# A change to a kernel

A Trainium2 kernel in Tile. Each change is traced through the code before it is run; then its result is given, and at the end why.

## The inputs

From the reference program:

~~~python
D_MODEL = 1024
BATCH = 1
SEQ = 256
DEPTH = 2
HEAD_DIM = 64
NSA_HEADS = 8
NSA_KV_GROUPS = 2
NSA_REP = NSA_HEADS // NSA_KV_GROUPS
CMP_LEN = 32
CMP_STRIDE = 16
CMP_HIDDEN = 128
SEL_BLOCK = 64
SEL_TOPK = 16
WINDOW = 512
MOBA_HEADS = 8
MOBA_BLOCK = 256
MOBA_TOPK = 3
Q_BLOCK = 128
D_FF = 2816
ROPE_THETA = 10000.0
EPS = 1e-6
NEG = -1e30
TINY = 1e-30
FORCE_BONUS = 1e4
NSA_WIDTH = NSA_HEADS * HEAD_DIM
NSA_KV_WIDTH = NSA_KV_GROUPS * HEAD_DIM
MOBA_WIDTH = MOBA_HEADS * HEAD_DIM
SPLIT_SIZES = (NSA_WIDTH, 3 * NSA_HEADS, NSA_KV_WIDTH, NSA_KV_WIDTH, NSA_KV_WIDTH, NSA_KV_WIDTH, NSA_KV_WIDTH, NSA_KV_WIDTH, MOBA_WIDTH, MOBA_WIDTH, MOBA_WIDTH, D_MODEL, D_MODEL)
IN_COLS = NSA_WIDTH + 3 * NSA_HEADS + 6 * NSA_KV_WIDTH + 3 * MOBA_WIDTH + 2 * D_MODEL
kernel_name = "hybrid_nsa_moba_macaron"
_drawn_inputs = setup_inputs
def setup_inputs(seed: int = 0) -> dict:
    key = jax.random.key(seed)
    ks = jax.random.split(key, 24)
    def w(k, shape, fan_in):
        return jax.random.normal(k, shape, jnp.float32) * (fan_in ** -0.5)
    def gain(k, shape):
        return 1.0 + 0.01 * jax.random.normal(k, shape, jnp.float32)
    L, Dm, F = DEPTH, D_MODEL, D_FF
    return {
        "x": jax.random.normal(ks[0], (BATCH, SEQ, Dm), jnp.float32),
        "ffn1_norm": gain(ks[1], (L, Dm)),
        "ffn1_wg": w(ks[2], (L, Dm, F), Dm),
        "ffn1_wu": w(ks[3], (L, Dm, F), Dm),
        "ffn1_wd": w(ks[4], (L, F, Dm), F),
        "mix_norm": gain(ks[5], (L, Dm)),
        "w_in": w(ks[6], (L, Dm, IN_COLS), Dm),
        "cmpk_pos": 0.1 * jax.random.normal(ks[7], (L, CMP_LEN, HEAD_DIM), jnp.float32),
        "cmpk_w1": w(ks[8], (L, CMP_LEN * HEAD_DIM, CMP_HIDDEN), CMP_LEN * HEAD_DIM),
        "cmpk_w2": w(ks[9], (L, CMP_HIDDEN, HEAD_DIM), CMP_HIDDEN),
        "cmpv_pos": 0.1 * jax.random.normal(ks[10], (L, CMP_LEN, HEAD_DIM), jnp.float32),
        "cmpv_w1": w(ks[11], (L, CMP_LEN * HEAD_DIM, CMP_HIDDEN), CMP_LEN * HEAD_DIM),
        "cmpv_w2": w(ks[12], (L, CMP_HIDDEN, HEAD_DIM), CMP_HIDDEN),
        "w_branch_nsa": w(ks[13], (L, NSA_WIDTH, Dm), NSA_WIDTH),
        "w_branch_moba": w(ks[14], (L, MOBA_WIDTH, Dm), MOBA_WIDTH),
        "w_out": w(ks[15], (L, Dm, Dm), Dm),
        "ffn2_norm": gain(ks[16], (L, Dm)),
        "ffn2_wg": w(ks[17], (L, Dm, F), Dm),
        "ffn2_wu": w(ks[18], (L, Dm, F), Dm),
        "ffn2_wd": w(ks[19], (L, F, Dm), F),
        "final_norm": gain(ks[20], (Dm,)),
    }
def setup_inputs(seed=0):
    import zlib
    import numpy as np
    out = dict(_drawn_inputs(seed))
    spreads = {}
    factors = {'ffn1_norm': 8.0,
     'mix_norm': 8.0,
     'cmpk_pos': 8.0,
     'ffn2_norm': 8.0,
     'final_norm': 34.802,
     'cmpv_pos': 8.0}
    for name, (base, spread) in spreads.items():
        noise = np.random.default_rng([zlib.crc32(name.encode()), seed]).standard_normal(out[name].shape)
        drawn = base * np.exp(spread * noise) if base else spread * noise
        out[name] = __import__('jax').numpy.asarray(drawn.astype(out[name].dtype))
    for name, factor in factors.items():
        out[name] = (out[name] * factor).astype(out[name].dtype)
    return out
~~~

## The kernel

This version passes the check below. Parts that the changes do not touch are left out, as marked.

~~~python
from contextlib import ExitStack
import numpy as np
import concourse.bass as bass
import concourse.tile as tile
from concourse import mybir
from concourse._compat import with_exitstack
F32 = mybir.dt.float32
F32R = mybir.dt.float32r
BF16 = mybir.dt.bfloat16
AF = mybir.ActivationFunctionType
OP = mybir.AluOpType
AX = mybir.AxisListType
S, D, L, F = 256, 1024, 2, 2816
HD, NH, G = 64, 8, 2
NT = S // 128
# ... lines 16 to 18 left out
NC_ = S // CMP_STRIDE - 1
EPS, NEG, TINY = 1e-6, -1e30, 1e-30
THETA = 10000.0
CONSTS = ("ident", "rope", "ropec", "cneg", "cok", "causal", "hmask", "sel")
# ... lines 23 to 30 left out
def constants():
# ... lines 32 to 37 left out
    t = np.arange(S)
    rope = table(t).reshape(NT, 128, 2 * HD).transpose(1, 0, 2)
    end = np.arange(NC_) * CMP_STRIDE + CMP_LEN - 1
    ropec = np.zeros((64, 2 * HD), f)
    for g in range(G):
        ropec[32 * g:32 * g + NC_] = table(end)
    ok = np.zeros((S, 16), bool)
    ok[:, :NC_] = end[None, :] <= t[:, None]
    ok = ok.reshape(NT, 128, 16).transpose(1, 0, 2)
    causal = np.where(np.arange(128)[None, :] <= np.arange(128)[:, None], f(0), f(NEG))
    hmask = (np.arange(128)[:, None] // 16 == np.arange(NH)[None, :]).astype(f)
    sel = np.zeros((2, 2, 32, 2, 32), f)
    for j in range(2):
        sel[j, :, np.arange(32), j, np.arange(32)] = 1
    sel = sel.reshape(128, 2, 32)
    return {
        "rope": np.ascontiguousarray(rope),
        "ropec": ropec,
        "cneg": np.ascontiguousarray(np.where(ok, f(0), f(NEG))),
        "cok": np.ascontiguousarray(ok.astype(f)),
        "causal": causal,
        "hmask": hmask,
        "sel": sel,
        "ident": np.eye(128, dtype=f),
    }
@with_exitstack
def hybrid_kernel(ctx: ExitStack, tc: tile.TileContext, T, out):
    nc = tc.nc
    PS = bass.MemoryType.PSUM
    const = ctx.enter_context(tc.tile_pool(name="const", bufs=1))
    wp = ctx.enter_context(tc.tile_pool(name="wp", bufs=1))
    p4 = ctx.enter_context(tc.tile_pool(name="p4", bufs=1))
    p2 = ctx.enter_context(tc.tile_pool(name="p2", bufs=1))
# ... lines 71 to 78 stand in the diff
        return p2.tile(shape, dt, name=name, tag="s2", bufs=7)
    def bank(tag, name, shape):
        return psum.tile(shape, F32, name=name, tag=tag)
    clock = [0]
    later = []
    side = {"gen": None, "need": None, "every": SIDE}
    flags = set()
# ... lines 86 to 93 stand in the diff
            return False
        try:
            side["need"] = next(side["gen"])
        except StopIteration:
            side["gen"] = None
        return True
# ... lines 100 to 105 stand in the diff
        nc.tensor.matmul(ps, x[1], w[0], start=False, stop=stop)
        tick()
    def tick():
        clock[0] += 1
        flush()
        split_tick()
        if clock[0] % side["every"] == 0:
            side_step()
    units, order, raws, done = [], {}, {}, {}
    def plan(key, src, shape):
        order[key] = len(units)
        units.append((src, shape))
    def plan_rows(key, w, r0, c0, k, n):
        plan(key, [w[r0:r0 + 128 * k, c0:c0 + n].rearrange("(k p) n -> p k n", p=128)], [128, k, n])
    for l in range(L):
        def plan_ffn(n):
            wg, wu, wd = T[f"ffn{n}_wg"], T[f"ffn{n}_wu"], T[f"ffn{n}_wd"]
            for f in range(F // 512):
                for nm, w in (("g", wg), ("u", wu)):
                    for h in range(2):
                        plan_rows((l, n, nm, f, h), w[l], 512 * h, 512 * f, 4, 512)
            for h in range(2):
                plan((l, n, "gu", h),
                     [w[l, 512 * h:512 * h + 512, F - 256:F].rearrange("(k p) n -> p k n", p=128) for w in (wg, wu)],
                     [128, 4, 2, 256])
            for f in range(NF):
                plan_rows((l, n, "d", f), wd[l], 256 * f, 0, 2, D)
        plan_ffn(1)
        for c0 in ORDER:
            if c0 is None:
# ... lines 136 to 139 left out
            for h in range(2):
                plan_rows((l, "in", c0, h), T["w_in"][l], 512 * h, c0, 4, WIDTH.get(c0, 512))
# ... lines 142 to 149 left out
    stream = {"loaded": 0, "hi": 0, "lo": 0, "low": 0, "last": 0}
    def load_to(n):
        while stream["loaded"] < min(n, len(units)):
            i = stream["loaded"]
            src, shape = units[i]
            raws[i] = wp.tile(shape, F32, name="raw", tag="raw", bufs=RAWS)
            h = shape[1] // 2
            for a in (slice(0, h), slice(h, 2 * h)) if i < 2 else (slice(0, 2 * h),):
                for j, s in enumerate(src):
                    if len(s.shape) == 4:
                        for q in range(2):
                            nc.sync.dma_start(raws[i][64 * q:64 * q + 64, a, j], s[q, :, a])
                    else:
                        nc.sync.dma_start(raws[i][:, a, j] if len(src) > 1 else raws[i][:, a], s[:, a])
            stream["loaded"] += 1
    parts, ends = [], []
    for i, (_, shape) in enumerate(units):
        step = max(1, shape[1] // (4 if i == 0 else 2))
        parts += [(i, slice(a, a + step)) for a in range(0, shape[1], step)]
        ends.append(len(parts))
    def split_hi():
        i, a = parts[stream["hi"]]
        if i not in done:
            load_to(i + 1)
            done[i] = [wp.tile(units[i][1], F32R, name=nm, tag=nm, bufs=BUFS) for nm in ("hi", "lo")]
        nc.scalar.copy(done[i][0][:, a], raws[i][:, a])
        stream["hi"] += 1
        stream["last"] = clock[0]
    def split_lo():
        i, a = parts[stream["lo"]]
        hi, lo = done[i]
        nc.vector.tensor_sub(lo[:, a], raws[i][:, a], hi[:, a].bitcast(F32))
        stream["lo"] += 1
        if stream["lo"] == ends[i]:
            del raws[i]
            load_to(i + 1 + RAWS)
    def split_tick():
        if clock[0] - stream["last"] < EVERY:
            return
        n = stream["hi"]
        if n < ends[min(stream["low"] + BUFS, len(units)) - 1]:
            split_hi()
        if stream["lo"] < n:
            split_lo()
    def get(*keys):
        stream["low"] = order[keys[0]]
        for k in keys:
            while stream["hi"] < ends[order[k]]:
                split_hi()
            while stream["lo"] < ends[order[k]]:
                split_lo()
        return [done[order[k]] for k in keys]
    x = const.tile([128, NT, D], F32, name="x")
    K = {}
    for nm in CONSTS:
        K[nm] = const.tile(list(T[nm].shape), F32, name="c_" + nm)
    ident = K["ident"]
    nc.sync.dma_start(ident, T["ident"])
    graw = const.tile([L * KD, len(NORMS), 128], F32, name="graw")
    for j, nm in enumerate(NORMS):
        nc.scalar.dma_start(graw[:, j], T[nm].rearrange("l (k p) -> (l k) p", p=128))
    xin = T["x"][0].rearrange("(t p) d -> p t d", p=128)
    for h in range(2):
        nc.sync.dma_start(x[:, :, 512 * h:512 * h + 512], xin[:, :, 512 * h:512 * h + 512])
        if h == 0:
            load_to(1)
    load_to(RAWS)
    for nm in CONSTS[1:]:
        nc.gpsimd.dma_start(K[nm], T[nm])
    gcol = const.tile([128, len(NORMS) * L, KD], F32, name="gcol")
    def gain_columns(j):
        n = L * KD
        p = bank("tr", "pG", [128, n])
        nc.tensor.transpose(p, graw[:, j], ident[:n, :n])
        nc.vector.tensor_copy(gcol[:, j * L:j * L + L].rearrange("p a k -> p (a k)"), p)
    hk = const.tile([128, 64], F32, name="hk")
# ... lines 226 to 233 stand in the diff
    spare = const.tile([128, 1], F32, name="spare")
    def more_constants():
        nc.vector.tensor_scalar(ropeq, K["rope"], HD ** -0.5, None, op0=OP.mult)
    class Norm:
        def __init__(self, i):
            self.g = gcol[:, i % 3 * L + i // 3] if i < 3 * L else None
            self.T = [None] * NT
            self.ss = [sm.tile([128, 3], F32, name=f"ss{t}", bufs=2) for t in range(NT)]
            self.v, self.r = [None] * NT, [None] * NT
            self.rh = [None] * NT
        def squares(self, t, c, n, i):
            sq = p2.tile([128, n], BF16, name="sq", tag="sq", bufs=1)
            nc.scalar.activation(sq, x[:, t, c:c + n], AF.Square, accum_out=self.ss[t][:, i:i + 1])
        def trans(self, t, h, wait=1):
            if h == 0:
                self.T[t] = [hTp("hT", [128, KD, 128], F32R) for _ in range(2)]
            hi, lo = self.T[t]
            p = bank("tr", "pT", [128, 4, 128])
            for k in range(4):
                f = 4 * h + k
                nc.tensor.transpose(p[:, k], x[:, t, 128 * f:128 * f + 128], ident)
            f = slice(4 * h, 4 * h + 4)
            xg = s2("xg", [128, 4, 128])
            nc.vector.tensor_mul(xg, p, self.g[:, f, None].to_broadcast([128, 4, 128]))
            nc.scalar.copy(hi[:, f], xg)
            defer(wait, lambda: nc.vector.tensor_sub(lo[:, f], xg, hi[:, f].bitcast(F32)))
        def root(self, t, n):
            v = sm.tile([128, 1], F32, name="v")
            nc.vector.tensor_scalar(v, self.ss[t][:, 0:1], 1.0 / D, EPS, op0=OP.mult, op1=OP.add)
            for i in range(1, n):
                nc.vector.scalar_tensor_tensor(v, self.ss[t][:, i:i + 1], 1.0 / D, v, op0=OP.mult, op1=OP.add)
# ... lines 265 to 267 left out
        def refine(self, t):
# ... lines 269 to 271 left out
            nc.vector.tensor_scalar(w, w, -0.5, 1.5, op0=OP.mult, op1=OP.add)
# ... lines 273 to 277 left out
    def transposes(pair, src):
        hi, lo = pair
        n = hi.shape[1]
        p = bank("tr", "pT", [128, n, 128])
        for k in range(n):
            nc.tensor.transpose(p[:, k], src[:, 128 * k:128 * k + 128], ident)
        nc.scalar.copy(hi, p)
        defer(1, lambda: nc.vector.tensor_sub(lo, p, hi.bitcast(F32)))
    def preload(func):
        nc.scalar.activation(spare, magic, func)
    def residual(nrm, t, h, ps, wait):
        xs = x[:, t, 512 * h:512 * h + 512]
        nc.vector.scalar_tensor_tensor(xs, ps, 0.5, xs, op0=OP.mult, op1=OP.add)
        defer(wait, lambda: nrm.trans(t, h))
        defer(wait + 1 if h else 2, lambda: nrm.squares(t, 512 * h, 512, h))
        if h == 1:
            defer(wait + 2, lambda: nrm.root(t, 2))
            defer(wait + 4, lambda: nrm.refine(t))
    def finish(nrm, g, y, t, h, ps):
        for i in range(h + 1):
            n = 512 // (h + 1)
            c = 512 * h + n * i
            xs = x[:, t, c:c + n]
            nc.vector.scalar_tensor_tensor(xs, ps[:, n * i:n * i + n], 0.5, xs, op0=OP.mult, op1=OP.add)
            nrm.squares(t, c, n, h + i)
        s = slice(512 * h, 512 * h + 512)
        if h == 1:
            nrm.root(t, 3)
        nc.vector.tensor_mul(y[:, s], x[:, t, s], g[:, s])
        if h == 1:
            nrm.refine(t)
            r = nrm.r[t]
            nc.vector.tensor_scalar(y[:, 0:512], y[:, 0:512], r, None, op0=OP.mult)
            nc.scalar.activation(y[:, s], y[:, s], AF.Copy, scale=r)
            for i, q in enumerate((nc.sync, nc.scalar)):
# ... lines 313 to 323 stand in the diff
                ps = [bank(f"a{t}", nm, [128, 512]) for t in range(NT)]
                steps = [(t, h) for t in range(NT) for h in range(2)] if f == 0 and nm == "g" and (l, n) != (0, 1) else \
                    [(t, h) for h in range(2) for t in range(NT)]
                for t, h in steps:
                    w = get(*((l, n, nm, f, i) for i in range(h if steps[1][1] == 0 else 0, h + 1)))[-1]
                    for k in range(4):
                        mm3(ps[t], nrm.lhs(4 * h + k, t), (w[0][:, k], w[1][:, k]), h == k == 0, h == 1 and k == 3)
                    if h == 0:
                        continue
                    if nm == "g":
                        nc.scalar.activation(sg[t], ps[t], AF.Silu, scale=nrm.r[t])
                    else:
# ... lines 336 to 341 stand in the diff
        for t in range(NT):
            ps = bank(f"a{t}", "gu", [128, 2, 256])
            for k in range(KD):
                wk = w[k // 4]
                mm3(ps, nrm.lhs(k, t), (wk[0][:, k % 4], wk[1][:, k % 4]), k == 0, k == KD - 1)
            sg = s2("sg", [128, 256])
            nc.scalar.activation(sg, ps[:, 0], AF.Silu, scale=nrm.r[t])
            nc.vector.scalar_tensor_tensor(sg, ps[:, 1], nrm.r[t], sg, op0=OP.mult, op1=OP.mult)
            act_T(hl, t, sg)
        nxt = Norm(3 * l + (1 if n == 1 else 3))
        if nxt.g is None:
            g = T["final_norm"]
            gfin = s4("gfin", [128, D])
            nc.sync.dma_start(gfin, bass.AP(tensor=g.tensor, offset=g.offset, ap=[[0, 128], [1, D]]))
            ys = [s4("y", [128, D]) for _ in range(NT)]
        else:
            preload(AF.Exp)
        TAIL = 2
        ps = [[bank(f"a{t}", "dn", [128, 512]) for _ in range(2)] for t in range(NT)]
        def some(f, t, h):
            w = get(*((l, n, "d", i) for i in range(min(f, NF - TAIL), f + 1)))[-1]
            s = slice(512 * h, 512 * h + 512)
            for c in range(2):
                lhs = [y[:, 128 * t:128 * t + 128] for y in actT[2 * f + c]]
                mm3(ps[t][h], lhs, (w[0][:, c, s], w[1][:, c, s]), f == c == 0, f == NF - 1 and c == 1)
        for f in range(NF - TAIL):
            for t in range(NT):
                for h in range(2):
                    some(f, t, h)
        for t in range(NT):
            for h in range(2):
                for f in range(NF - TAIL, NF):
                    some(f, t, h)
                if nxt.g is None:
# ... lines 376 to 383 stand in the diff
        t2 = s2("rt2", [128, n, HD])
# ... lines 385 to 395 stand in the diff
        for j, nm in enumerate(("cmpk", "cmpv")):
            w2[j] = sm.tile([128, HD], F32, name=f"w2{j}", bufs=1)
            praw[j] = sm.tile([16, 2, HD], F32, name=f"pos{j}", bufs=1)
            pos[j] = sm.tile([128, 16], F32, name=f"posT{j}", bufs=1)
        def load_small():
            for j, nm in enumerate(("cmpk", "cmpv")):
                nc.sync.dma_start(praw[j], T[nm + "_pos"][l].rearrange("(h l) d -> l h d", h=2))
                nc.sync.dma_start(w2[j], T[nm + "_w2"][l])
        def project(key, lhs, nk, n, cb):
            w = get(*(key + (h,) for h in range(nk // 4)))
            for t in range(NT):
                ps = bank("a0", "pr", [128, n])
                for k in range(nk):
                    wk = w[k // 4]
                    mm3(ps, lhs(k, t), (wk[0][:, k % 4], wk[1][:, k % 4]), k == 0, k == nk - 1)
# ... lines 411 to 433 stand in the diff
                transposes(pair, a[:, t].rearrange("p h d -> p (h d)"))
                if t == NT - 1:
                    flags.add((l, flag))
                yield None
        def scaled(name, o, coef):
            a = s2(name, [128, NH, HD])
            nc.vector.tensor_mul(a, o, coef[:, :, None].to_broadcast([128, NH, HD]))
            return a
        def weights_of(s, gt):
            c = sm.tile([128, NH], F32, name="cf")
# ... lines 444 to 450 stand in the diff
                pp = bank("tr", "pP", [128, 16])
                nc.tensor.transpose(pp, praw[j].rearrange("l h d -> l (h d)"), ident[:16, :16])
                nc.scalar.copy(pos[j], pp)
        vbd = [None]
        def compress():
            for j in range(2):
                p = bank("tr", "pK", [128, G, S])
                for g in range(G):
                    for t in range(NT):
                        nc.tensor.transpose(p[:, g, 128 * t:128 * t + 128],
                                            kcd[:, t, j, g].rearrange("p u d -> p (u d)"), ident)
                x2 = s2("x2", [128, 16, G, 16])
                pv = p.rearrange("p g (c i) -> p i g c", i=16)
                for h in range(2):
                    r = slice(64 * h, 64 * h + 64)
                    nc.vector.tensor_add(x2[r, :, :, 0:NC_], pv[r, :, :, h:h + NC_],
                                         pos[j][r, :, None, None].to_broadcast([64, 16, G, NC_]))
                for a in range(2):
                    src = x2[:, 8 * a:8 * a + 8, :, 0:NC_]
                    hi, lo = (X2[a][:, :, j, u, :, 0:NC_] for u in range(2))
                    nc.scalar.copy(hi, src)
# ... lines 472 to 477 stand in the diff
            for j in range(2):
                hp = bank("sc", "hp", [128, G, 16])
                nc.tensor.matmul(hp.rearrange("p g c -> p (g c)"), HH[:, j], K["sel"][:, j], start=True, stop=True)
                hp = hp[:, :, 0:NC_]
                hx.append(sm.tile([128, G, NC_], F32, name="hx", bufs=2))
                nc.scalar.copy(hx[j], hp)
                y = sm.tile([128, G, NC_], F32, name="hy", bufs=1)
                nc.vector.tensor_mul(y, hx[j], hx[j])
                nc.vector.tensor_scalar(y, y, 0.044715, 1.0, op0=OP.mult, op1=OP.add)
                nc.vector.tensor_mul(y, y, hx[j])
                th.append(sm.tile([128, G, NC_], F32, name="hth", bufs=2))
                nc.scalar.activation(th[j], y, AF.Tanh, scale=float(np.sqrt(2 / np.pi)))
                nc.vector.tensor_scalar(th[j], th[j], 0.5, 0.5, op0=OP.mult, op1=OP.add)
                if j == 0:
                    nc.vector.tensor_mul(hk.rearrange("p (g c) -> p g c", g=G)[:, :, 0:NC_], th[0], hx[0])
                else:
                    for g in range(G):
                        nc.vector.tensor_mul(hv[:, 4 * g:4 * g + 4, 0:NC_],
                                             th[1][:, g, None, :].to_broadcast([128, 4, NC_]),
                                             hx[1][:, g, None, :].to_broadcast([128, 4, NC_]))
                yield None
            cp = bank("sc", "cp", [64, HD])
            nc.tensor.matmul(cp, hk, w2[0], start=True, stop=True)
            t1 = sm.tile([64, HD], F32, name="ct1", bufs=1)
            nc.vector.tensor_mul(t1, cp, K["ropec"][:, 0:HD])
            t2 = sm.tile([64, HD], F32, name="ct2", bufs=1)
            for a, b in ((0, 32), (32, 0)):
                nc.vector.tensor_mul(t2[:, a:a + 32], cp[:, b:b + 32], K["ropec"][:, HD + a:HD + a + 32])
            kc2 = sm.tile([64, 2, HD], F32, name="kc2", bufs=1)
            nc.vector.tensor_add(kc2, t1[:, None, :].to_broadcast([64, 2, HD]), t2[:, None, :].to_broadcast([64, 2, HD]))
            cp = bank("sc", "cp", [128, HD])
            nc.tensor.matmul(cp, hv.rearrange("p h c -> p (h c)"), w2[1], start=True, stop=True)
            vbd[0] = p2.tile([128, NH, HD], F32, name="vbd", tag="vbd", bufs=1)
            nc.vector.tensor_mul(vbd[0], cp[:, None, :].to_broadcast([128, NH, HD]),
                                 K["hmask"][:, :, None].to_broadcast([128, NH, HD]))
# ... lines 513 to 521 stand in the diff
            w = get(*((l, "w1", a) for a in range(2)))
            ps = bank("a0", "hh", [128, 2, CMP_HIDDEN])
            for i in range(16):
                for u in range(2):
                    nc.tensor.matmul(ps, X2[i // 8][:, i % 8].rearrange("p j u g c -> p (j u g c)"), w[i // 8][u][:, i % 8],
                                     start=i == u == 0, stop=i == 15 and u == 1)
# ... lines 528 to 533 stand in the diff
            for i in range(len(S_) + 2):
                for d in range(3):
                    if 0 <= i - d < len(S_):
                        S_[i - d][d]()
                yield None
# ... lines 539 to 550 stand in the diff
                nc.scalar.activation(s, s, AF.Exp)
                nc.vector.tensor_mul(s, s, K["cok"][:, t, None, :].to_broadcast([128, NH, 16]))
                su = sm.tile([128, NH], F32, name="csu")
                nc.vector.tensor_reduce(su, s, axis=AX.X, op=OP.add)
                st["s"], st["c"] = s, weights_of(su, gate[:, t, :, 0])
            def s2_():
                pt = bank("tr", "cpt", [128, 128])
                nc.tensor.transpose(pt, st["s"].rearrange("p h c -> p (h c)"), ident)
                st["pT"] = sm.tile([128, 128], F32, name="cpT", bufs=2)
                nc.scalar.copy(st["pT"], pt)
            def s3():
                o = bank("a1", "co", [128, NH, HD])
# ... lines 563 to 592 stand in the diff
                    for i in range(per):
                        for c in range(nk):
# ... lines 595 to 642 stand in the diff
            for t in range(NT):
# ... lines 644 to 653 stand in the diff
            nc.vector.tensor_scalar(gate[:, t], gate[:, t], 0.5, 0.5, op0=OP.mult, op1=OP.add)
# ... lines 655 to 670 stand in the diff
                hidden()
            elif c0 >= C_GA:
                j, h = divmod(c0 - C_GA, 1024)
                if j not in gts:
                    gts[j] = [s4("gt", [128, D]) for _ in range(NT)]
                project_in(c0, lambda t, ps: nc.scalar.activation(gts[j][t][:, h:h + 512], ps, AF.Tanh, scale=nrm.rh[t]))
            elif c0 == C_G:
                project_in(c0, cb_g)
                positions()
                flags.add((l, "G"))
# ... lines 681 to 692 stand in the diff
                                                                  AF.Copy, scale=nrm.r[t]), "VB")
        mT = [[hTp("mT", [128, KD, 128], F32R) for _ in range(2)] for _ in range(NT)]
        for j, (nm, sT) in enumerate((("w_branch_nsa", sA), ("w_branch_moba", sB))):
            side_until((l, ("sA", "sB")[j]))
            if j == 1:
                preload(AF.Silu)
            for h in range(2):
                s = slice(512 * h, 512 * h + 512)
                def cb(t, ps):
                    g = gts[j][t][:, s]
                    nc.vector.scalar_tensor_tensor(g, g, 1.0, ps, op0=OP.add, op1=OP.mult)
                    if j == 1:
                        m = gts[0][t][:, s]
                        nc.vector.tensor_add(m, m, g)
                        defer(5, lambda h=h: transposes([y[:, 4 * h:4 * h + 4] for y in mT[t]], m))
                project((l, nm, h), lambda k, t: (sT[0][:, t, k], sT[1][:, t, k]), 4, 512, cb)
        nxt = Norm(3 * l + 2)
# ... lines 710 to 715 stand in the diff
    for t in range(NT):
        nrm.trans(t, 0, 0)
        split_hi()
        flush()
        split_lo()
        defer(ST[t], lambda t=t: nrm.trans(t, 1))
    for t in range(NT):
        for h in range(2):
            defer(7 + h, lambda t=t, h=h: nrm.squares(t, 512 * h, 512, h))
        defer(9, lambda t=t: nrm.root(t, 2))
        defer(10, lambda t=t: nrm.refine(t))
    for j in range(1, len(NORMS)):
        defer(14 + j, lambda j=j: gain_columns(j))
    defer(17, more_constants)
    for l in range(L):
        nrm = ffn(l, 1, nrm)
        nrm = mixer(l, nrm)
        nrm = ffn(l, 2, nrm)
_INS = ["x", "ffn1_norm", "ffn1_wg", "ffn1_wu", "ffn1_wd", "mix_norm", "w_in", "cmpk_pos", "cmpk_w1", "cmpk_w2",
        "cmpv_pos", "cmpv_w1", "cmpv_w2", "w_branch_nsa", "w_branch_moba", "w_out", "ffn2_norm", "ffn2_wg",
        "ffn2_wu", "ffn2_wd", "final_norm"]
def kernel(**inputs):
    import concourse.bacc as _bacc
    import concourse.tile as _tile
    from concourse.bass_utils import run_bass_kernel_spmd as _run
    nc = _bacc.Bacc("TRN2", target_bir_lowering=False, num_devices=1)
    arrays, T = {}, {}
    given = {n: np.ascontiguousarray(inputs[n]) for n in _INS}
    for n, a in {**given, **constants()}.items():
        arrays[f"in_{n}"] = a
        T[n] = nc.dram_tensor(f"in_{n}", a.shape, mybir.dt.from_np(a.dtype), kind="ExternalInput").ap()
    out = nc.dram_tensor("out_0", (1, S, D), F32, kind="ExternalOutput").ap()
# ... lines 748 to 751 left out
~~~

## The check

Each version is built for the chip and then run in the instruction-level simulator with its race detector on. The run must end, and the outputs must be finite and agree with the reference within bounds. A version can fail by a data race, a semaphore race, a deadlock, NaN or inf, wrong values, a read of memory that it has not written, or a refusal by the build. The simulator fills memory that was never written with NaN and refuses most reads of bytes that still belong to an earlier tile. Tile gives a tile its slot at its first write; tiles of one tag take their slots in the order in which the code first writes them, while other ready work may be reordered; a deadlock over slots is found when the kernel is built.

## Change 1, to the kernel above

~~~diff
--- before.py
+++ after.py
@@ -71,8 +71,14 @@
     sm = ctx.enter_context(tc.tile_pool(name="sm", bufs=4))
     psum = ctx.enter_context(tc.tile_pool(name="psum", bufs=2, space=PS))
     ctx.enter_context(tc.manual_schedule())
+    slots, held = list(range(15)), {}
     def s4(name, shape, dt=F32):
-        return p4.tile(shape, dt, name=name, tag="s4", bufs=14)
+        i = slots.pop(0)
+        a = p4.tile(shape, dt, name=name, tag=f"s4_{i}", bufs=1)
+        held[id(a)] = i, a
+        return a
+    def drop(*tiles):
+        slots.extend(held.pop(id(a))[0] for a in tiles)
     def hTp(name, shape, dt):
         return p4.tile(shape, dt, name=name, tag="hT", bufs=4)
     def s2(name, shape, dt=F32):
@@ -86,8 +92,8 @@
     def defer(n, fn):
         later.append((clock[0] + n, fn))
         later.sort(key=lambda e: e[0])
-    def flush():
-        while later and later[0][0] <= clock[0]:
+    def flush(ahead=0):
+        while later and later[0][0] <= clock[0] + ahead:
             later.pop(0)[1]()
     def side_step():
         if side["gen"] is None or (side["need"] and side["need"] not in flags):
@@ -100,6 +106,7 @@
     def side_until(flag):
         while flag not in flags:
             assert side_step(), flag
+            flush(1)
     def mm3(ps, x, w, start, stop):
         nc.tensor.matmul(ps, x[0], w[0], start=start, stop=False)
         nc.tensor.matmul(ps, x[0], w[1], start=False, stop=False)
@@ -226,8 +233,7 @@
     nc.gpsimd.memset(hk, 0.0)
     hv = const.tile([128, NH, 16], F32, name="hv")
     nc.gpsimd.memset(hv, 0.0)
-    kbd = const.tile([128, G, 2, 16], F32, name="kbd")
-    nc.gpsimd.memset(kbd, 0.0)
+    kbd = const.tile([128, G, 2, 16], F32R, name="kbd")
     magic = const.tile([128, 1], F32, name="magic")
     nc.gpsimd.memset(magic, -0.5)
     ropeq = const.tile([128, NT, 2 * HD], F32, name="ropeq")
@@ -313,11 +319,12 @@
                 s = slice(512 * i, 512 * i + 512)
                 q.dma_start(out[0, 128 * t:128 * t + 128, s], y[:, s])
     def ffn(l, n, nrm):
-        actT = []
+        actT, tiles = [], []
         def act_T(hl, t, a):
             defer(AD, lambda: transposes([y[:, :, 128 * t:128 * t + 128] for y in hl], a))
         for f in range(F // 512):
             hl = [s4("aT" + nm, [128, 4, S], F32R) for nm in "hl"]
+            tiles += hl
             actT += [[y[:, k] for y in hl] for k in range(4)]
             sg = [s2("sg", [128, 512]) for _ in range(NT)]
             for nm in "gu":
@@ -336,6 +343,7 @@
                         nc.vector.scalar_tensor_tensor(sg[t], ps[t], nrm.r[t], sg[t], op0=OP.mult, op1=OP.mult)
                         act_T(hl, t, sg[t])
         aT = s4("aT", [128, 2, 2, S], F32R)
+        tiles.append(aT)
         hl = [aT[:, j] for j in range(2)]
         actT += [[y[:, k] for y in hl] for k in range(2)]
         w = get(*((l, n, "gu", h) for h in range(2)))
@@ -376,8 +384,9 @@
                     finish(nxt, gfin, ys[t], t, h, ps[t][h])
                 else:
                     residual(nxt, t, h, ps[t][h], 4 + t)
+        drop(*tiles)
         return nxt
-    def rope(dst, ps, r, t, n, tab, dup):
+    def rope(dst, ps, r, t, n, tab, split):
         C = tab[:, t, None, 0:HD].to_broadcast([128, n, HD])
         t1 = s2("rt1", [128, n, HD])
         nc.vector.scalar_tensor_tensor(t1, ps, r, C, op0=OP.mult, op1=OP.mult)
@@ -385,11 +394,13 @@
         for a, b in ((0, 32), (32, 0)):
             Sn = tab[:, t, None, HD + a:HD + a + 32].to_broadcast([128, n, 32])
             nc.vector.scalar_tensor_tensor(t2[:, :, a:a + 32], ps[:, :, b:b + 32], r, Sn, op0=OP.mult, op1=OP.mult)
-        if dup:
+        if split:
+            nc.vector.tensor_add(t1, t1, t2)
+            nc.scalar.copy(dst[:, :, 0], t1)
+            defer(1, lambda: nc.vector.tensor_sub(dst[:, :, 1], t1, dst[:, :, 0].bitcast(F32)))
+        else:
             nc.vector.tensor_add(dst, t1[:, :, None, :].to_broadcast([128, n, 2, HD]),
                                  t2[:, :, None, :].to_broadcast([128, n, 2, HD]))
-        else:
-            nc.vector.tensor_add(dst, t1, t2)
     def mixer(l, nrm):
         w2, pos = {}, {}
         praw = {}
@@ -411,23 +422,37 @@
                 cb(t, ps)
         def project_in(c0, cb, flag=None):
             project((l, "in", c0), nrm.lhs, KD, WIDTH.get(c0, 512), cb)
-            flags.add((l, flag))
+            defer(2, lambda: flags.add((l, flag)))
         gate = sm.tile([128, NT, NH, 3], F32, name="gate", bufs=2)
         kcd = s4("kcd", [128, NT, 2, G, 2, HD])
         ksd = s4("ksd", [128, NT, 2, G, 2, HD])
         vv = p2.tile([128, NT, 2, G * HD], F32, name="vv", tag="vv", bufs=1)
-        qa = s4("qa", [128, NT, NH, HD])
+        qa = [s4("qa", [128, NH, 2, HD], F32R) for _ in range(NT)]
         X2 = [s4("X2", [128, 8, 2, 2, G, 16], F32R) for _ in range(2)]
         for a in range(2):
             nc.gpsimd.memset(X2[a].rearrange("p i j u g c -> p (i j u g) c")[:, :, NC_:].bitcast(F32), 0.0)
-        def pairs_T(src, n, d, need=None):
-            for a in range(0, n, 2):
-                p = bank("tr", "pQ", [128, 2, S])
+        def queries_T(src, d):
+            for t in range(NT):
+                d.append(s4("qT", [128, NH, 128], F32R))
+                for a in range(0, NH, 4):
+                    p = bank("tr", "pQ", [128, 4, 128])
+                    for i in range(4):
+                        nc.tensor.transpose(p[:, i], src[t][:, a + i].rearrange("p u d -> p (u d)").bitcast(F32), ident)
+                    nc.scalar.copy(d[t][:, a:a + 4], p)
+                drop(src[t])
+                yield None
+        def keys_T(src, pairs, hi, lo):
+            for a in range(pairs):
+                p = bank("tr", "pK2", [128, 2, S])
                 for i in range(2):
                     for t in range(NT):
-                        nc.tensor.transpose(p[:, i, 128 * t:128 * t + 128], src[:, t, a + i], ident)
-                nc.scalar.copy(d[:, a:a + 2], p)
-                yield need
+                        nc.tensor.transpose(p[:, i, 128 * t:128 * t + 128],
+                                            src(t, 2 * a + i).rearrange("p u d -> p (u d)"), ident)
+                h = hi(a)
+                nc.scalar.copy(h, p)
+                defer(1, lambda a=a, h=h, p=p: nc.vector.tensor_sub(lo(a), p, h.bitcast(F32)))
+                if a % 2:
+                    yield None
         def halves(hl, a, flag):
             for t in range(NT):
                 pair = hl[0][:, t], hl[1][:, t]
@@ -444,7 +469,11 @@
             nc.vector.tensor_scalar(c, s, TINY, None, op0=OP.max)
             nc.vector.reciprocal(c, c)
             if gt is not None:
-                nc.vector.tensor_mul(c, c, gt)
+                if len(gt.shape) == 3:
+                    c2 = c.rearrange("p (h j) -> p h j", j=2)
+                    nc.vector.tensor_mul(c2, c2, gt)
+                else:
+                    nc.vector.tensor_mul(c, c, gt)
             return c
         def positions():
             for j in range(2):
@@ -472,6 +501,7 @@
                     nc.vector.tensor_sub(lo, src, hi.bitcast(F32))
                 if j == 1:
                     flags.add((l, "X2"))
+                    drop(kcd)
                 yield None
         def compress_more():
             hx, th = [], []
@@ -513,9 +543,8 @@
             yield None
             kp = bank("tr", "kp", [128, G, 32])
             nc.tensor.transpose(kp.rearrange("p g c -> p (g c)"), kc2.rearrange("p u d -> p (u d)"), ident[:64, :64])
-            for u in range(2):
-                r = slice(64 * u, 64 * u + 64)
-                nc.scalar.copy(kbd[r, :, u, :], kp[r, :, 0:16])
+            nc.scalar.copy(kbd[:, :, 0], kp[:, :, 0:16])
+            nc.vector.tensor_sub(kbd[:, :, 1], kp[:, :, 0:16], kbd[:, :, 0].bitcast(F32))
         HH = sm.tile([128, 2, CMP_HIDDEN], F32, name="HH", bufs=1)
         def hidden():
             side_until((l, "X2"))
@@ -528,6 +557,7 @@
                 if i % 2:
                     tick()
             nc.scalar.copy(HH, ps)
+            drop(*X2)
             flags.add((l, "HH"))
         def attend_all(jobs):
             S_ = [list(j) for j in jobs]
@@ -539,12 +569,12 @@
         def compressed(t, qT, dst):
             st = {}
             def s1():
-                sp = bank("sc", "cs", [128, NH, 16])
-                for a in range(4):
-                    nc.tensor.matmul(sp[:, 2 * a:2 * a + 2, :], qT[:, a, 128 * t:128 * t + 128], kbd[:, a // 2],
-                                     start=True, stop=True)
+                sp = bank("sc", "cs", [128, NH, 2, 16])
+                for h in range(NH):
+                    nc.tensor.matmul(sp[:, h], qT[t][:, h], kbd[:, h // 4], start=True, stop=True)
                 s = sm.tile([128, NH, 16], F32, name="cs1", bufs=2)
-                nc.vector.tensor_add(s, sp, K["cneg"][:, t, None, :].to_broadcast([128, NH, 16]))
+                nc.vector.tensor_add(s, sp[:, :, 0], K["cneg"][:, t, None, :].to_broadcast([128, NH, 16]))
+                nc.vector.tensor_add(s, s, sp[:, :, 1])
                 m = sm.tile([128, NH], F32, name="cm")
                 nc.vector.tensor_reduce(m, s, axis=AX.X, op=OP.max)
                 nc.vector.tensor_sub(s, s, m[:, :, None].to_broadcast([128, NH, 16]))
@@ -563,30 +593,30 @@
                 nc.tensor.matmul(o, st["pT"], vbd[0], start=True, stop=True)
                 nc.gpsimd.tensor_add(dst, dst, scaled("aC", o, st["c"]))
             return s1, s2_, s3
-        HEADS = [0, 2, 4, 6, 1, 3, 5, 7]
-        def attend(t, qT, kT, v, finish):
+        def attend(t, heads, nj, qT, kT, v, finish):
             nk = t + 1
             per = 4 // nk
+            items = [(h, j) for h in heads for j in range(nj)]
             O = {}
-            for h0 in range(0, NH, per):
-                heads = HEADS[h0:h0 + per]
+            for i0 in range(0, len(items), per):
+                some = items[i0:i0 + per]
                 st = {}
-                def s1(h0=h0, heads=heads, st=st):
-                    if h0 == 0:
+                def s1(i0=i0, some=some, st=st):
+                    if i0 == 0:
                         O["su"] = sm.tile([128, NH], F32, name="su")
                     sp = bank("sc", "s", [128, per, 128 * nk])
-                    for i, h in enumerate(heads):
-                        r = slice(64 * (h % 2), 64 * (h % 2) + 64)
-                        nc.tensor.matmul(sp[:, i], qT[r, h // 2, 128 * t:128 * t + 128], kT(h)[r, 0:128 * nk],
-                                         start=True, stop=True)
+                    for i in range(0, per, nj):
+                        h = some[i][0]
+                        for u in range(2):
+                            nc.tensor.matmul(sp[:, i:i + nj], qT[t][:, h], kT(h, u, 128 * nk), start=u == 0, stop=u == 1)
                     own = sp[:, :, 128 * t:128 * t + 128]
                     nc.vector.tensor_add(own, own, K["causal"][:, None, :].to_broadcast([128, per, 128]))
                     m = sm.tile([128, per], F32, name="m")
                     nc.vector.tensor_reduce(m, sp, axis=AX.X, op=OP.max, negate=True)
                     P = s2("P", [128, per, nk, 128])
-                    for i, h in enumerate(heads):
+                    for i in range(per):
                         nc.scalar.activation(P[:, i].rearrange("p a b -> p (a b)"), sp[:, i], AF.Exp,
-                                             bias=m[:, i:i + 1], accum_out=O["su"][:, h:h + 1])
+                                             bias=m[:, i:i + 1], accum_out=O["su"][:, i0 + i:i0 + i + 1])
                     st["P"] = P
                 def s2_(st=st):
                     pt = bank("tr", "pt", [128, per * nk, 128])
@@ -595,48 +625,54 @@
                             nc.tensor.transpose(pt[:, i * nk + c], st["P"][:, i, c], ident)
                     st["pT"] = s2("pT", [128, per * nk, 128])
                     nc.scalar.copy(st["pT"], pt)
-                def s3(h0=h0, heads=heads, st=st):
-                    if h0 == 0:
+                def s3(i0=i0, some=some, st=st):
+                    if i0 == 0:
                         O["o"] = bank("a1", "o", [128, NH, HD])
-                    for i, h in enumerate(heads):
+                    for i, (h, j) in enumerate(some):
                         for c in range(nk):
-                            nc.tensor.matmul(O["o"][:, h], st["pT"][:, i * nk + c], v(h, c),
+                            nc.tensor.matmul(O["o"][:, i0 + i], st["pT"][:, i * nk + c], v(h, c, j),
                                              start=c == 0, stop=c == nk - 1)
-                    if h0 + per == NH:
+                    if i0 + per == len(items):
                         finish(O["o"], O["su"])
                 yield s1, s2_, s3
         qb, kb, vb = [], [], []
         def attention():
             yield from compress()
             yield (l, "KV2")
-            ksT = s4("ksT", [128, 4, S])
-            qaT = s4("qaT", [128, 4, S])
-            yield from pairs_T(ksd.rearrange("p t j g u d -> p t (j g) (u d)"), 4, ksT)
+            ks = [s4("ksT", [128, G, 2, S], F32R) for _ in range(2)]
+            qaT = []
+            yield from keys_T(lambda t, i: ksd[:, t, i % 2, i // 2], G, lambda g: ks[0][:, g], lambda g: ks[1][:, g])
+            drop(ksd)
             yield (l, "Q")
-            yield from pairs_T(qa.rearrange("p t (a u) d -> p t a (u d)", u=2), 4, qaT)
+            yield from queries_T(qa, qaT)
             yield (l, "HH")
             yield from compress_more()
             A = s4("A", [128, NT, NH, HD])
             jobs = []
             for t in range(NT):
-                for j in range(2):
-                    def fin(o, c, t=t, j=j):
-                        c = weights_of(c, gate[:, t, :, 1 + j])
-                        if j == 0:
-                            nc.vector.tensor_mul(A[:, t], o, c[:, :, None].to_broadcast([128, NH, HD]))
-                        else:
-                            nc.gpsimd.tensor_add(A[:, t], A[:, t], scaled("aS", o, c))
-                    jobs += attend(t, qaT, lambda h, j=j: ksT[:, 2 * j + h // 4],
-                                   lambda h, c, j=j: vv[:, c, j, HD * (h // 4):HD * (h // 4) + HD], fin)
+                for g in range(G):
+                    hs = slice(4 * g, 4 * g + 4)
+                    def fin(o, su, t=t, hs=hs):
+                        a = scaled("aS", o, weights_of(su, gate[:, t, hs, 1:3])).rearrange("p (h j) d -> p h j d", j=2)
+                        nc.gpsimd.tensor_add(A[:, t, hs], a[:, :, 0], a[:, :, 1])
+                    jobs += attend(t, range(4 * g, 4 * g + 4), 2, qaT, lambda h, u, n: ks[u][:, h // 4, :, 0:n],
+                                   lambda h, c, j: vv[:, c, j, HD * (h // 4):HD * (h // 4) + HD], fin)
                 jobs.append(compressed(t, qaT, A[:, t]))
             yield from attend_all(jobs)
+            drop(*ks, *qaT)
             sA.extend(s4("s" + nm, [128, NT, 4, 128], F32R) for nm in "hl")
             yield from halves(sA, A, "sA")
+            drop(A)
             yield (l, "KB")
-            qbT = s4("qbT", [128, 4, S])
-            kbT = s4("kbT", [128, 4, S])
-            yield from pairs_T(qb[0].rearrange("p t (a u) d -> p t a (u d)", u=2), 4, qbT)
-            yield from pairs_T(kb[0].rearrange("p t (a u) d -> p t a (u d)", u=2), 4, kbT)
+            qbT = []
+            kbT = [[], []]
+            def half(u, a):
+                if a % 2 == 0:
+                    kbT[u].append(s4("kbT", [128, 4, S], F32R))
+                return kbT[u][a // 2][:, a % 2 * 2:a % 2 * 2 + 2]
+            yield from queries_T(qb, qbT)
+            yield from keys_T(lambda t, i: kb[t][:, i], NH // 2, lambda a: half(0, a), lambda a: half(1, a))
+            drop(*kb)
             yield (l, "VB")
             B = s4("B", [128, NT, NH, HD])
             jobs = []
@@ -644,10 +680,13 @@
                 def fin(o, su, t=t):
                     c = weights_of(su, None)
                     nc.vector.tensor_mul(B[:, t], o, c[:, :, None].to_broadcast([128, NH, HD]))
-                jobs += attend(t, qbT, lambda h: kbT[:, h // 2], lambda h, c: vb[0][:, c, h], fin)
+                jobs += attend(t, range(NH), 1, qbT, lambda h, u, n: kbT[u][h // 4][:, h % 4:h % 4 + 1, 0:n],
+                               lambda h, c, j: vb[0][:, c, h], fin)
             yield from attend_all(jobs)
+            drop(*qbT, *kbT[0], *kbT[1], *vb)
             sB.extend(s4("s" + nm, [128, NT, 4, 128], F32R) for nm in "hl")
             yield from halves(sB, B, "sB")
+            drop(B)
         sA, sB = [], []
         def cb_g(t, ps):
             nc.scalar.activation(gate[:, t], ps[:, 0:24].rearrange("p (h r) -> p h r", r=3), AF.Tanh, scale=nrm.rh[t])
@@ -655,16 +694,15 @@
             src = ps[:, 24:280].rearrange("p (j g d) -> p (j g) d", j=2, g=G)
             nc.scalar.activation(kcd[:, t].rearrange("p j g u d -> p (j g) u d"),
                                  src[:, :, None, :].to_broadcast([128, 2 * G, 2, HD]), AF.Copy, scale=nrm.r[t])
-            rope(ksd[:, t, 0], ps[:, 280:408].rearrange("p (g d) -> p g d", g=G), nrm.r[t], t, G, K["rope"], True)
+            rope(ksd[:, t, 0], ps[:, 280:408].rearrange("p (g d) -> p g d", g=G), nrm.r[t], t, G, K["rope"], False)
         def cb_kv2(t, ps):
             nc.scalar.activation(vv[:, t, 0], ps[:, 0:128], AF.Copy, scale=nrm.r[t])
             nc.scalar.activation(vv[:, t, 1], ps[:, 256:384], AF.Copy, scale=nrm.r[t])
-            rope(ksd[:, t, 1], ps[:, 128:256].rearrange("p (g d) -> p g d", g=G), nrm.r[t], t, G, K["rope"], True)
-        def cb_rope(d, tab):
-            return lambda t, ps: rope(d[:, t], ps.rearrange("p (h d) -> p h d", d=HD), nrm.r[t], t, NH, tab, False)
+            rope(ksd[:, t, 1], ps[:, 128:256].rearrange("p (g d) -> p g d", g=G), nrm.r[t], t, G, K["rope"], False)
+        def cb_rope(d, tab, split):
+            return lambda t, ps: rope(d(t), ps.rearrange("p (h d) -> p h d", d=HD), nrm.r[t], t, NH, tab, split)
         side["gen"], side["need"] = attention(), (l, "G")
         load_small()
-        qb.append(s4("qb", [128, NT, NH, HD]))
         gts = {}
         for c0 in ORDER:
             if c0 is None:
@@ -681,12 +719,13 @@
             elif c0 == C_KV2:
                 project_in(c0, cb_kv2, "KV2")
             elif c0 == C_Q:
-                project_in(c0, cb_rope(qa, ropeq), "Q")
+                project_in(c0, cb_rope(lambda t: qa[t], ropeq, True), "Q")
             elif c0 == C_QB:
-                project_in(c0, cb_rope(qb[0], ropeq))
+                qb.extend(s4("qb", [128, NH, 2, HD], F32R) for _ in range(NT))
+                project_in(c0, cb_rope(lambda t: qb[t], ropeq, True))
             elif c0 == C_KB:
-                kb.append(s4("kb", [128, NT, NH, HD]))
-                project_in(c0, cb_rope(kb[0], K["rope"]), "KB")
+                kb.extend(s4("kb", [128, NH, 2, HD]) for _ in range(NT))
+                project_in(c0, cb_rope(lambda t: kb[t], K["rope"], False), "KB")
             else:
                 vb.append(s4("vb", [128, NT, NH, HD]))
                 project_in(c0, lambda t, ps: nc.scalar.activation(vb[0][:, t], ps.rearrange("p (h d) -> p h d", d=HD),
@@ -710,6 +749,7 @@
         for h in range(2):
             project((l, "w_out", h), lambda k, t: (mT[t][0][:, k], mT[t][1][:, k]), KD, 512,
                     lambda t, ps: residual(nxt, t, h, ps, 4 + t if h else 17))
+        drop(*sA, *sB, *gts[0], *gts[1])
         return nxt
     gain_columns(0)
     nrm = Norm(0)
~~~

### Trace

1. Hunks in order.
   - `s4` becomes 15 tags `s4_0..14` with bufs=1, a FIFO list `slots` and `drop`.
   - `flush(ahead)`, and `flush(1)` in `side_until`.
   - `kbd` becomes F32R and loses its memset.
   - `ffn` collects `tiles` and drops them.
   - `rope` gains `split`: hi, and a deferred lo.
   - `project_in` defers its flag by 2.
   - `qa` becomes two [128,8,2,64] F32R tiles; `queries_T` and `keys_T` replace `pairs_T`, on tag "tr".
   - `weights_of` accepts a 3-D gate.
   - `drop(kcd)`, `kbd` fill, `drop(*X2)`, `compressed` with sp [128,8,2,16].
   - `attend` runs over (head, j) items.
   - `attention` uses the new layouts and drops; then `cb_rope`, `qb`, `kb` and the final drop.

2. Tile sizes. aT 4·256·4 = 4096 B; qa 8·2·64·4 = 4096; X2 8·2·2·2·16·4 = 4096; ks 2·2·256·4 = 4096; qT 8·128·4 = 4096; y and gt 1024·4 = 4096. Every slot is 4 KiB, so the region grows from 14 to 15 slots, 4096 B a partition. RAWS and BUFS stand in left-out lines, so the total against about 208 KiB cannot be formed.

3. Can `slots.pop(0)` meet an empty list? An ffn holds 5·2+1 = 11, and the last one adds gfin and two ys: 14. The mixer starts with kcd, ksd, qa×2, X2×2 = 6. After compress and `hidden` there remain ksd and qa×2; ks adds 2, ksd goes, and each `qT` is followed by `drop(src[t])`. With A that is ks2+qT2+A = 5. The main stream can add gts 4, qb 2, kb 2, vb 1 = 9, giving 14. Then `drop(*ks, *qaT)` leaves 10, sA makes 12, `drop(A)` leaves 11. `queries_T(qb…)` peaks at 12 and ends at 11. `keys_T` adds four kbT: sA2+gts4+qbT2+kb2+vb1+kbT4 = 15, exactly the list. `drop(*kb)` precedes B, so B makes 14. The place of `None` in ORDER is not printed; if X2 lives longer, A is not yet made either, because it waits for "HH".

4. Does every mixer tile come back before the next ffn? sA, sB and gts go at the end. `drop(B)` needs one more generator step after the flag "sB"; the moba and w_out projections make 16+32 ticks, each able to call `side_step` subject to `every`. SIDE is not printed. One leaked B would still leave 14 slots for an ffn.

5. Is a dropped tile touched later in the code? `drop(src[t])` follows both transposing groups. X2 is dropped after the 32 matmuls and HH. `drop(*tiles)` follows the last `some`. A and B are read inside `halves`, whose deferred sub reads `p` and `hi`, not A or B. gts[0] is read by the transposes deferred 5, and w_out's 32 ticks pass before the final drop. `held` keeps the object, so an id cannot be reused while it is a key.

6. The deferred lo of the queries. Could `queries_T` read `dst[:, :, 1]` unwritten? The sub is due at clock+1 and the "Q" flag at clock+2; `later` is sorted, so the sub is emitted first. qb has no named flag but is read only after "KB". That requires QB before KB in ORDER, which is not printed; the former generator already read qb[0] after the same "KB" wait.

7. Late flags and `assert side_step()`. `hidden` waits for X2, which needs only "G", set at once after `positions()`. sA needs KV2, Q and HH. sB needs VB, whose flag lands 2 ticks on, while the nsa projection before it has 2·2·4 ticks. Only Q as the very last projection would trip the assertion. ORDER's text is left out; nothing printed puts Q there.

8. `keys_T` keeps two "tr" banks awaiting deferred subs, and the tag has two. Does a third bank create a cycle? A third use by `queries_T` or another `keys_T` step is PE transposes and a ScalarE copy; neither precedes the first sub on VectorE, so that sub can run and free the bank. `nrm.trans` would be dangerous, since its `tensor_mul(xg, p…)` is on VectorE ahead of the sub. Its deferrals of 4+t or 17 come from ffn tails or w_out, when this generator has not passed "G" or has already flagged "sB". A tick flushes before `side_step`, and `side_until` flushes after each step, so at most one step is pending.

9. `half(1, a)` allocates inside the deferred lambda. Trips a=0,1 share a step, then a=2,3; equal due times keep insertion order, so a=0 makes list entry 0 and a=2 entry 1. The first attend step is beyond the `yield (l, "VB")`, with a flush between.

10. `kbd` without its memset: are all bytes written? kc2 [64,2,64] transposes to [128,64], all partitions. `kbd[:, :, 0]` and `[:, :, 1]` each cover G·16 columns, and those two are all of dimension 2. Row 15 of each group comes from the zeroed `hk`, so it is finite. The sub has one PSUM input; the Trainium skill allows VectorE at most one.

11. Algebra. qT partitions 0–63 hold q hi and 64–127 q lo; ksd and kb duplicate k in both halves. Hence `start=u == 0` gives (qhi+qlo)·khi and u=1 adds klo. For `compressed`, one matmul gives both products as 2×16 columns, added separately after `cneg`.

12. `attend` by hand. t=0: nk=1, per=4, items (0,0),(0,1),(1,0),(1,1); sp is 4·128 fp32, one bank; i=0 and 2 each write 2 columns of items from [128,2,128]. t=1: nk=2, per=2, one head, 2·256 = 512 fp32. A later `start` clears bits of the whole bank, but the Trainium skill says it clears bits, not data, and the earlier pair has already finished accumulating. Last trip i0=6, i0+per=8 calls `finish`. su column i0+i is (h,j) in the order that `"p (h j) -> p h j"` and gate 1:3 expect. MoBA: h=7 reads kbT[u][1][:, 3:4], written by a=3 at 2:4.

13. A is first written by `tensor_add(A[:, t, hs], …)` for both g, and `compressed` for that t is the later job, so its `dst` is written by then. GpSimd reads `a` in SBUF only.

14. New operand types: qT, ks, kbT and kbd are F32R tiles written by ScalarE copies or VectorE subs; transposes use `.bitcast(F32)` on F32R sources against the fp32 `ident`.

15. Weighing. No certain fault appears. The riskiest access is the lo half of kbT with all 15 slots held; `drop(*kb)` ahead of B closes the count, and the flush between steps closes the read. What remains is the unseen ORDER and the extra 4096 B. The version is expected to build and agree with the reference.

Verdict before the run: it passes the check (chance of passing: 77 in 100).

### Result

The version passed the check. It also gave the right result on a Trainium2 chip.

## Why change 1 passed

A near version read memory that it had not written, or went out of bounds:

~~~text
RuntimeError: Attempt to read data for sbuf tensor sl_3124 (id: 429) accessed memory that's potentially conflicting with
  - qT_2752 (line 77, id: 381)
~~~

From that version to this one:

~~~diff
--- before.py
+++ after.py
@@ -93,6 +93,6 @@
         later.append((clock[0] + n, fn))
         later.sort(key=lambda e: e[0])
-    def flush():
-        while later and later[0][0] <= clock[0]:
+    def flush(ahead=0):
+        while later and later[0][0] <= clock[0] + ahead:
             later.pop(0)[1]()
     def side_step():
@@ -107,4 +107,5 @@
         while flag not in flags:
             assert side_step(), flag
+            flush(1)
     def mm3(ps, x, w, start, stop):
         nc.tensor.matmul(ps, x[0], w[0], start=start, stop=False)
@@ -439,7 +440,6 @@
                         nc.tensor.transpose(p[:, i], src[t][:, a + i].rearrange("p u d -> p (u d)").bitcast(F32), ident)
                     nc.scalar.copy(d[t][:, a:a + 4], p)
-                    if a + 4 == NH:
-                        drop(src[t])
-                    yield None
+                drop(src[t])
+                yield None
         def keys_T(src, pairs, hi, lo):
             for a in range(pairs):
@@ -452,5 +452,6 @@
                 nc.scalar.copy(h, p)
                 defer(1, lambda a=a, h=h, p=p: nc.vector.tensor_sub(lo(a), p, h.bitcast(F32)))
-                yield None
+                if a % 2:
+                    yield None
         def halves(hl, a, flag):
             for t in range(NT):
~~~

The weakest place is the low half of `sB`. `halves` calls `transposes`, which copies `hi` at once but queues the low half: `defer(1, lambda: nc.vector.tensor_sub(lo, p, hi.bitcast(F32)))`. The flag "sB" is set in the t=1 step. When `side_until` runs these steps itself, no tick comes between them, so nothing due at clock+1 is emitted. The next `project` then reads `sT[1][:, t, k]` in its first `mm3`, before that call's `tick()`.

Here the coarser yields let ticks reach the `halves` steps before `side_until` is called, so the `flush()` in `tick()` emits the subtraction first; `flush(1)` after each `side_step()` would emit it if `side_until` ran them. If the flag was already set during a tick, the t=0 subtraction was flushed by the start of that tick, and four `mm3` calls precede the first t=1 read.

The near version lacks `flush(1)`. Its message names `sl`, the low tile of `sA` (or of `sB`), over bytes of a `qT`. By the stated checker rule a tile gets its slot at its first write, so a read emitted before that write finds the earlier tile's bytes. The matmul of w_branch_moba is the likely reader; the message does not name it. The near version also yielded more often in `queries_T` and `keys_T`, which likely left the `halves` steps to `side_until`. The coarser yields without `flush(1)`: not run.

The trace in hindsight. The forecast was right. Step 8 carries the line "`side_until` flushes after each step", and step 9 relies on it, but they apply it to `keys_T` and `kbT`. Step 8's "at most one step is pending" is too strong: `tick` runs `side_step` after its flush, and `side_until` flushes only after its own step, so a step taken in the last tick is still pending while the first step of `side_until` runs. Step 5 looks at `halves` only for its reads of A and B; the queued write of the low `sB` half, which the near version missed, is never followed to `project`.

Step 7 is false in "Only Q as the very last projection would trip the assertion": `project_in(c0, cb_kv2, "KV2")` has the same flag deferred by 2, and sA also waits for KV2, so KV2 last would trip it too.

Steps 2, 3, 4, 6 and 7 leaned on left-out lines for space, ORDER or SIDE. The pass settles for this build that space suffices, the 15 slots do not run out and no assertion trips.

To carry over. When a generator step queues a write for a later tick and sets its flag at once, check that the loop waiting on that flag emits the queued write before the first read. Check both ways the flag can be reached: in a tick and in the waiting loop.
